# A change to a kernel

A Trainium2 kernel in Tile. Each change is traced through the code before it is run; then its result is given, and at the end why.

## The inputs

From the reference program:

~~~python
D_MODEL = 1024
BATCH = 1
SEQ = 1024
DEPTH = 2
A_WIDTH = D_MODEL // 2
A_GROUPS = 4
A_GROUP_DIM = A_WIDTH // A_GROUPS
CHUNK = 128
B_WIDTH = D_MODEL // 2
POOL_WINDOWS = (2, 4, 8, 16)
B_GROUP_DIM = B_WIDTH // len(POOL_WINDOWS)
HEAD_DIM = 64
C_HEADS = (3 * D_MODEL) // (8 * HEAD_DIM)
C_WIDTH = C_HEADS * 2 * HEAD_DIM
D_PATTERNS = ((128, 1), (512, 4), (2048, 16))
D_HEADS_PER_GROUP = D_MODEL // (4 * HEAD_DIM)
D_HEADS = D_HEADS_PER_GROUP * len(D_PATTERNS)
D_QKV_WIDTH = D_HEADS * HEAD_DIM
D_OUT_WIDTH = D_HEADS_PER_GROUP * HEAD_DIM
Q_BLOCK = 128
ROPE_THETA = 500000.0
ROPE_DIM = HEAD_DIM // 4
D_FF = 2816
CONV_WIDTH = 3
EPS = 1e-6
MAX_POS_OFFSET = 1024
kernel_name = "hybrid_gmlp_pool_diffattn_dilated_block"
~~~

The reference program's inputs, by name, type and shape:

~~~text
x: float32 [1, 1024, 1024]
positions: int32 [1, 1024]
norm_mix: float32 [2, 1024]
norm_ffn: float32 [2, 1024]
final_norm: float32 [1024]
even_w_in: float32 [1, 1024, 1536]
gmlp_v_gain: float32 [1, 512]
gmlp_w_s: float32 [1, 4, 128, 128]
gmlp_b_s: float32 [1, 4, 128]
pool_w: float32 [1, 4, 128, 128]
pool_scale: float32 [1, 512]
even_w_out: float32 [1, 1024, 1024]
odd_w_in: float32 [1, 1024, 4608]
lambda_q1: float32 [1, 64]
lambda_k1: float32 [1, 64]
lambda_q2: float32 [1, 64]
lambda_k2: float32 [1, 64]
subln_gain: float32 [1, 128]
odd_w_out: float32 [1, 1024, 1024]
ffn_w_up: float32 [2, 1024, 5632]
ffn_conv_w: float32 [2, 3, 1, 2816]
ffn_conv_b: float32 [2, 2816]
ffn_w_down: float32 [2, 2816, 1024]
~~~

## The kernel

This version passes the check below. Parts that the changes do not touch are left out, as marked.

~~~python
import functools
import math
from contextlib import ExitStack
import concourse.bass as bass
import concourse.tile as tile
from concourse import mybir
from concourse.masks import make_identity
from concourse._compat import with_exitstack
F32 = mybir.dt.float32
F32R = mybir.dt.float32r
I32 = mybir.dt.int32
AF = mybir.ActivationFunctionType
ALU = mybir.AluOpType
PSUM = bass.MemoryType.PSUM
DRAM = bass.MemoryType.DRAM
P = 128
D = 1024
S = 1024
KT = D // P
HF = 512
FF = 2816
NFF = FF // P
CHUNKS = (2, 4, 4, 4, 4, 4)
EPS = 1e-6
NEG = -1.0e30
LAMBDA_INIT = 0.8 - 0.6 * math.exp(-0.3)
ROPE_THETA = 500000.0
WINDOWS = (2, 4, 8, 16)
QK_C = (0, 1, 2, 3, 4, 5)
QK_D = (6, 7, 8, 9, 10, 11)
V_C = (12, 13, 14)
V_D = (15, 16, 17)
OUT_A = (6, 7, 0, 1, 2, 3)
OUT_B = (4, 5)
PC_MIX = (0, 8)
PC_FFN = (16, 24)
PC_FIN = 32
PC_VG = 40
PC_PS = 44
PC_SUB = 48
PC_CB = (49, 71)
PC_CW = (93, 159)
NPC = 225
CC_INV = 0
CC_SGN = 1
CC_CNT = 2
NCC = 2 + 15
NARROW = (18432 - 16512 - 512) // 4
@with_exitstack
def tile_block(
    ctx: ExitStack,
    tc: tile.TileContext,
    xT,
# ... lines 54 to 64 left out
    w_ooutb,
    w_up,
    w_dn,
    out,
):
    nc = tc.nc
    V, A, G, T = nc.vector, nc.scalar, nc.gpsimd, nc.tensor
    const = ctx.enter_context(tc.tile_pool(name="const", bufs=1))
    dram = ctx.enter_context(tc.tile_pool(name="dram", bufs=1, space=DRAM))
    wraw_p = ctx.enter_context(tc.tile_pool(name="wraw", bufs=2))
    wsp_p = ctx.enter_context(tc.tile_pool(name="wsp", bufs=4))
    hn_p = ctx.enter_context(tc.tile_pool(name="hn", bufs=1))
    ps_mm = ctx.enter_context(tc.tile_pool(name="ps_mm", bufs=2, space=PSUM))
    ident = const.tile([P, P], F32, name="ident")
    make_identity(nc, ident)
    narrow = const.tile([P, NARROW], F32, name="narrow")
# ... lines 81 to 88 left out
    def pcol(c):
        return prm_sb[:, c : c + 1]
    hph, hpl = (
        [[hn_p.tile([P, 2, HF], F32R, name=f"hp{x}_{m}_{h}") for h in range(2)] for m in range(KT // 2)] for x in "hl"
    )
    hnh, hnl = ([[t[k // 2][h][:, k % 2, :] for h in range(2)] for k in range(KT)] for t in (hph, hpl))
    h_dram = dram.tile([KT, P, S], F32, name="h_dram")
    y_dram = dram.tile([KT, P, S], F32, name="y_dram")
    u_dram = dram.tile([S, 3, 4, 66], F32, name="u_dram")
    a_dram = dram.tile([NFF, P, S], F32, name="a_dram")
    def w_tiles():
        return [wsp_p.tile([P, 1024], F32R, tag=f"w{x}", name=f"w{x}") for x in "hl"]
    class Weights:
        def __init__(self, src, ncol=2048):
            self.w = ncol // 2
            self.parts = []
            for i in range(2):
                raw = wraw_p.tile([P, self.w], F32, tag="raw", name="raw")
                nc.sync.dma_start(raw, src[:, i * self.w : (i + 1) * self.w])
                wh, wl = (t[:, : self.w] for t in w_tiles())
                A.copy(wh, raw)
                V.tensor_sub(wl, raw, wh.bitcast(F32))
                self.parts.append((wh, wl))
        def __call__(self, o, n):
            i, o = o // self.w, o % self.w
            return [t[:, o : o + n] for t in self.parts[i]]
    load_w = Weights
    ahead = {}
    def get_w(src, i, key, ncol=2048):
        return ahead.pop((key, i)) if (key, i) in ahead else load_w(src[i], ncol)
    def load_ahead(src, i, key, ncol=2048):
        ahead[key, i] = load_w(src[i], ncol)
    ps_turn = [0]
    def ps_acc(name):
        ps_turn[0] = (ps_turn[0] + 1) % 3
        if ps_turn[0]:
            return ps_mx.tile([P, HF], F32, tag="mx", name=name)
        return ps_mm.tile([P, HF], F32, tag="mm", name=name)
    def mm3(ps, lh, ll, rh, rl, first, last, more=False):
        T.matmul(ps, lh, rh, start=first, stop=False, skip_group_check=more)
        T.matmul(ps, lh, rl, start=False, stop=False, skip_group_check=more)
        T.matmul(ps, ll, rh, start=False, stop=last, skip_group_check=more)
    def proj_T(ps, w, c0, half, ncol=256, kts=None):
        kts = range(KT) if kts is None else kts
        n = len(kts)
        for i, kt in enumerate(kts):
            mm3(ps, *w(i * ncol + c0, P), hnh[kt][half], hnl[kt][half], i == 0, i == n - 1)
    def split(hi, lo, src):
        A.copy(hi, src)
        V.tensor_sub(lo, src, hi.bitcast(F32))
    def rsqrt(pool, y, v, n, wide=P):
        t = pool.tile([P, wide], F32, tag="rs_t", name="rs_t", bufs=1)
        t = t[:, :n]
        V.tensor_scalar(y.bitcast(I32), v.bitcast(I32), 1, None, op0=ALU.logical_shift_right)
        V.tensor_scalar(y.bitcast(I32), y.bitcast(I32), -1, 0x5F3759DF, op0=ALU.mult, op1=ALU.add)
        for _ in range(3):
            V.tensor_tensor(t, y, y, op=ALU.mult)
            V.scalar_tensor_tensor(t, t, -0.5, v, op0=ALU.mult, op1=ALU.mult)
            V.scalar_tensor_tensor(y, t, 1.5, y, op0=ALU.add, op1=ALU.mult)
    class Norm:
        def __init__(self, pool):
            self.pool = pool
            self.sums = {}
        def add(self, c0, kt, src):
            w = src.shape[-1]
            if kt == 0:
                self.sums[c0] = self.pool.tile([P, w], F32, tag="nsum", name="nsum", bufs=2)
                A.activation(self.sums[c0], src, AF.Square)
            else:
                sq = self.pool.tile([P, w], F32, tag="nsq", name="nsq", bufs=2)
                A.activation(sq, src, AF.Square)
                V.tensor_add(self.sums[c0], self.sums[c0], sq)
        def stats(self, c0):
            s = self.sums[c0]
            n = s.shape[-1] // P
            ps = ps_sm.tile([P, HF], F32, tag="sm", name="ps_n")
            for j in range(n):
                T.matmul(ps[:, j : j + 1], s[:, j * P : (j + 1) * P], ones, start=True, stop=True)
            v = self.pool.tile([P, P], F32, tag="n_v", name="n_v", bufs=2)
            y = self.pool.tile([P, P], F32, tag="n_y", name="n_y", bufs=2)
            V.tensor_scalar(v[:, :n], ps[:, :n], 1.0 / D, EPS, op0=ALU.mult, op1=ALU.add)
            rsqrt(self.pool, y[:, :n], v[:, :n], n)
            rb = self.pool.tile([P, n, P], F32, tag="nsq", name="n_rb", bufs=2)
            V.tensor_copy(rb, y[:, :n].unsqueeze(2).to_broadcast([P, n, P]))
            pb = ps_sm.tile([P, HF], F32, tag="sm", name="ps_b")
            for j in range(n):
                T.matmul(pb[:, j * P : (j + 1) * P], rb[:, j, :], ident, start=True, stop=True)
            return pb[:, : n * P], y
        def apply(self, c0, srcs, gcol):
            pb, _ = self.stats(c0)
            w = srcs[0].shape[-1]
            half, o = c0 // HF, c0 % HF
            for kt in range(KT):
                t = self.pool.tile([P, w], F32, tag="nt", name="n_t", bufs=2)
                V.scalar_tensor_tensor(t, srcs[kt], pcol(gcol + kt), pb, op0=ALU.mult, op1=ALU.mult)
                split(hnh[kt][half][:, o : o + w], hnl[kt][half][:, o : o + w], t)
    def rope_tables(cosT, sinT, ang, n, tmp):
        posi = n.bitcast(I32)
        for b in range(4):
            nc.sync.dma_start(posi[b * 32 : b * 32 + 32], pos[b % 2].partition_broadcast(32))
        V.tensor_copy(ang, posi)
        V.tensor_scalar(ang, ang, cst_sb[:, CC_INV : CC_INV + 1], None, op0=ALU.mult)
        magic = 12582912.0
        V.tensor_scalar(n, ang, 1.0 / (2 * math.pi), magic, op0=ALU.mult, op1=ALU.add)
        V.tensor_scalar(n, n, magic, None, op0=ALU.subtract)
        c1 = 6.28125
        c2 = 0.00193500518798828125
        c3 = 2 * math.pi - c1 - c2
        for c in (c1, c2, c3):
            V.scalar_tensor_tensor(ang, n, -c, ang, op0=ALU.mult, op1=ALU.add)
        pif = 3.1415925
        V.tensor_scalar(ang, ang, pif, -pif, op0=ALU.min, op1=ALU.max)
        A.activation(tmp, ang, AF.Abs)
        A.activation(sinT, ang, AF.Sin)
        A.activation(cosT, tmp, AF.Sin, bias=halfpi, scale=-1.0)
        V.tensor_scalar(sinT, sinT, cst_sb[:, CC_SGN : CC_SGN + 1], None, op0=ALU.mult)
    class FFN:
        def __init__(self, layer, stack):
            self.layer = layer
            hp = stack.enter_context(tc.tile_pool(name=f"ffh{layer}", bufs=1, reuse_waits="tile"))
            self.raw_p = stack.enter_context(tc.tile_pool(name=f"ffr{layer}", bufs=4, reuse_waits="tile"))
            self.np = tc.tile_pool(name=f"ffn{layer}", bufs=1, reuse_waits="tile")
            self.tile = lambda x, m, h, t: hp.tile([P, 2, HF], t, tag=f"{x}{m}{h}", name=f"{x}_{m}_{h}")
            self.H = self.blocks("h", F32)
            self.hT = self.rows(self.H)
            self.norm = Norm(self.np.__enter__())
            self.forms = {}
        def blocks(self, x, t):
            return [[self.tile(x, m, h, t) for h in range(2)] for m in range(KT // 2)]
        def rows(self, blocks):
            return [[blocks[k // 2][h][:, k % 2, :] for h in range(2)] for k in range(KT)]
        def add(self, kt, half, ps):
            h = self.hT[kt][half]
            V.tensor_tensor(h, ps, h, op=ALU.add)
            self.norm.add(half * HF, kt, h)
            nc.sync.dma_start(h_dram[kt, :, half * HF : (half + 1) * HF], h)
        def apply(self, half):
            pb, _ = self.norm.stats(half * HF)
            H = self.H
            if half == 0:
                self.X = self.blocks("x", F32R)
            X = self.X
# ... lines 231 to 238 left out
            def scaled(m):
                for kt in (2 * m, 2 * m + 1):
                    t = self.hT[kt][half]
                    V.scalar_tensor_tensor(t, t, pcol(PC_FFN[self.layer] + kt), pb, op0=ALU.mult, op1=ALU.mult)
            def put(name, m, src):
                hi, lo = self.B[name]
                split(hi[m], lo[m], src)
            if half == 0:
                for m in range(4):
                    scaled(m)
                    put("b11" if m < 2 else "b21", m % 2, H[m][0])
                return
            for m in range(2):
                scaled(m)
# ... lines 253 to 263 left out
            self.B["t4"] = [[self.tile("h", m, 1, F32R) for m in ms] for ms in ((0, 1), (2, 3))]
# ... lines 265 to 267 left out
        def raw(self, j):
            f = self.forms[j] = {}
            src = w_up[self.layer, j].rearrange("p (k x c) -> p k x c", x=2, c=P)
            for i, x in enumerate("ag"):
                f[x] = self.raw_p.tile([P, 1024], F32, tag="wr", name="wr")
                nc.sync.dma_start(f[x].rearrange("p (k c) -> p k c", c=P), src[:, :, i, :])
        def hi(self, j, n, src):
            t = self.forms[j][n] = [x[:, : src.shape[-1]] for x in w_tiles()] + [src]
            A.copy(t[0], src)
        def lo(self, j, n):
            h, l, src = self.forms[j][n]
            V.tensor_sub(l, src, h.bitcast(F32))
        def form(self, j, n, part):
            if part == 1:
                return self.lo(j, n)
            if n == 0:
                self.raw(j)
            f = self.forms[j]
            a, g = f["a"], f["g"]
            c0, c1 = slice(0, HF), slice(HF, S)
            if n == 0:
                self.hi(j, 0, a)
            elif n == 1:
                q = f["q"] = wraw_p.tile([P, 1024], F32, tag="raw", name="q")
                V.tensor_add(q[:, c0], g[:, c0], g[:, c1])
                V.tensor_add(q[:, c1], q[:, c0], a[:, c0])
                self.hi(j, 1, q)
            elif n == 2:
                q = f["q"]
                V.tensor_add(q[:, c0], a[:, c0], g[:, c0])
                V.tensor_add(q[:, c1], q[:, c1], a[:, c1])
                self.hi(j, 2, q)
            else:
                self.hi(j, 3, g[:, c1])
        def forms_of(self, j, n):
            self.form(j, n, 0)
            self.form(j, n, 1)
        def ahead(self, i):
            for j in range(2):
                self.forms_of(j, i)
        PRODUCTS = {
# ... lines 309 to 311 left out
        def product(self, j, n):
            st = self.st.setdefault(j, {})
            tile_n, block, b, opens = self.PRODUCTS[n]
            bank = {2: "y", 3: "z", 5: "z"}.get(n, "x")
            if opens:
                st[bank] = ps_mm.tile([P, HF], F32, tag="mm", name="ps_x") if n == 1 else ps_mx.tile(
                    [P, HF], F32, tag="mx", name=f"ps_{bank}")
            wh, wl, _ = self.forms[j][tile_n]
            bh, bl = self.B[b]
            for k in range(4):
                c = slice(block * HF + k * P, block * HF + (k + 1) * P)
                mm3(st[bank], wh[:, c], wl[:, c], bh[k // 2][:, k % 2, :], bl[k // 2][:, k % 2, :], opens and k == 0, k == 3, not opens)
            self.read(j, n, st)
        def read(self, j, n, st):
            ep = self.ep
            def copy(key, bank):
                st[key] = ep.tile([P, HF], F32, tag="sb", name=f"f_{key}", bufs=5)
                A.copy(st[key], st[bank])
            if n == 1:
                copy("x1", "x")
            elif n == 2:
                st["a"] = ep.tile([P, P + S], F32, tag="f_a", name="f_a", bufs=2)
                G.memset(st["a"][:, 0:2], 0.0)
                V.tensor_tensor(st["a"][:, 2 : 2 + HF], st["y"], st["x1"], op=ALU.add)
            elif n == 3:
                copy("z1", "z")
            elif n == 4:
                copy("u2", "x")
            elif n == 5:
                V.tensor_tensor(st["a"][:, 2 + HF : 2 + S], st["z"], st["u2"], op=ALU.add)
            elif n == 6:
                st["g1"] = ep.tile([P, HF], F32, tag="sb", name="f_g1", bufs=5)
                V.tensor_tensor(st["g1"], st["x"], st["z1"], op=ALU.add)
        def conv(self, j):
            st, a = self.st[j], self.st[j]["a"]
            cw = PC_CW[self.layer] + 3 * j
            acc = st["acc"] = self.H[j % 4][0].rearrange("p a b -> p (a b)")
            A.activation(acc, a[:, 2 : 2 + S], AF.Identity, bias=pcol(PC_CB[self.layer] + j), scale=pcol(cw + 2))
            V.scalar_tensor_tensor(acc, a[:, 1 : 1 + S], pcol(cw + 1), acc, op0=ALU.mult, op1=ALU.add)
            V.scalar_tensor_tensor(acc, a[:, 0:S], pcol(cw), acc, op0=ALU.mult, op1=ALU.add)
            A.activation(acc, acc, AF.Gelu_apprx_tanh)
        def gate(self, j):
            st = self.st.pop(j)
            acc = st["acc"]
            V.scalar_tensor_tensor(acc[:, :HF], acc[:, :HF], -1.0, st["x"], op0=ALU.mult, op1=ALU.mult)
            V.scalar_tensor_tensor(acc[:, HF:], acc[:, HF:], -1.0, st["g1"], op0=ALU.mult, op1=ALU.mult)
            nc.sync.dma_start(a_dram[j], acc)
        def up(self):
            self.st = {}
            both = (0, 1)
            for n in (1, 2):
                for j in both:
                    self.product(j, n)
            for j in both:
                self.forms_of(j, 2)
            for n in (3, 4):
                for j in both:
                    self.product(j, n)
            for j in both:
                self.forms_of(j, 3)
            for n in (5, 6):
                for j in both:
                    self.product(j, n)
                    if n == 5:
                        self.conv(j)
                    else:
                        self.forms_of(2, j)
            for j in both:
                self.product(j, 7)
                self.gate(j)
                self.forms_of(2, 2 + j)
            for j in range(2, NFF):
                nxt = j + 1 if j + 1 < NFF else None
                def form(n, part):
                    if nxt is not None:
                        self.form(nxt, n, part)
                self.product(j, 1)
                if j > 2:
                    self.form(j, 3, 1)
                self.product(j, 2)
                if j > 2:
                    self.gate(j - 1)
                form(0, 0)
                if nxt is None:
                    self.fetch(0)
                self.product(j, 4)
                form(0, 1)
                if nxt is None:
                    self.residual(0)
                self.product(j, 3)
                form(1, 0)
                self.product(j, 6)
                form(1, 1)
                if nxt is None:
                    self.residual(1)
                self.product(j, 5)
                form(2, 0)
                if nxt is None:
                    load_ahead(w_dn[self.layer], 0, f"dn{self.layer}")
                    self.fetch(1)
                self.product(j, 7)
                self.conv(j)
                form(2, 1)
                form(3, 0)
            self.gate(NFF - 1)
        FIRST = [sum(CHUNKS[:c]) for c in range(len(CHUNKS))]
        def residual(self, i):
            new = [[self.tile("x", m, h, F32) for h in range(2)] for m in (2 * i, 2 * i + 1)]
            self.xT = (self.xT if i else []) + [[t[:, k, :] for t in pair] for pair in new for k in range(2)]
            for kt in range(4 * i, 4 * i + 4):
                for half in range(2):
                    nc.sync.dma_start(self.xT[kt][half], h_dram[kt, :, half * HF : (half + 1) * HF])
        def fetch(self, c):
            if c >= len(CHUNKS):
                return
            for i in range(CHUNKS[c]):
                raw = self.raw_p.tile([P, 2, HF], F32, tag="wr", name="ar")
                nc.sync.dma_start(raw.rearrange("p a b -> p (a b)"), a_dram[self.FIRST[c] + i])
                split(hph[i][c % 2], hpl[i][c % 2], raw)
        def down(self, c, norm, after, follow):
# ... lines 432 to 434 left out
            ws = {}
            def mm(n, c0, w):
                wi = n * P // ncol
                if wi not in ws:
                    ws[wi] = get_w(w_dn[self.layer], tiles + wi, f"dn{self.layer}")
                ps = ps_acc("ps_d")[:, :w]
                half, o = c0 // HF, c0 % HF
# ... lines 442 to 445 left out
                h = self.xT[n][half][:, o : o + w]
                V.tensor_tensor(h, ps, h, op=ALU.add)
                if last:
                    norm.add(c0, n, h)
            if not last:
                for n in range(KT):
                    for half in range(2):
                        mm(n, half * HF, HF)
                return
            for c0, w in ((0, HF), (HF, HF)) if follow else ((0, HF), (HF, HF // 2), (HF + HF // 2, HF // 2)):
                for n in range(KT):
                    mm(n, c0, w)
                    if c0 == HF and n % 4 == 3 and follow:
                        load_ahead(*follow[n // 4])
                after(norm, c0, [self.xT[k][c0 // HF][:, c0 % HF : c0 % HF + w] for k in range(KT)])
        def run(self, after, follow=()):
            self.np.__exit__(None, None, None)
            with tc.tile_pool(name=f"ffe{self.layer}", bufs=1, reuse_waits="tile") as self.ep:
                self.up()
            with tc.tile_pool(name=f"ffm{self.layer}", bufs=1, reuse_waits="tile") as np_:
                norm = Norm(np_)
                for c in range(len(CHUNKS)):
                    if c > 0:
                        self.fetch(c + 1)
                    self.down(c, norm, after, follow)
    def out_proj(ff):
        for pair in range(2):
            ws = [get_w(w_eout, pair * 2 + i, "eout") for i in range(2)]
            for half in range(2):
                for i in range(2):
                    for n in range(2):
                        kt = (pair * 2 + i) * 2 + n
                        ps = ps_acc("ps_o")
                        proj_T(ps, ws[i], n * P, half)
                        ff.add(kt, half, ps)
                    if pair == 1 and half == 1:
                        ff.ahead(i)
                if pair == 1:
                    ff.apply(half)
    def odd_mixer():
        stack = ExitStack()
        with stack:
            ent = stack.enter_context
            qk_p = ent(tc.tile_pool(name="od_qk", bufs=2))
            st_p = ent(tc.tile_pool(name="od_st", bufs=1))
            op = ent(tc.tile_pool(name="od", bufs=1))
            wk = ent(tc.tile_pool(name="od_wk", bufs=2))
            sm = ent(tc.tile_pool(name="od_sm", bufs=4))
            ps_sc = ent(tc.tile_pool(name="ps_sc", bufs=3, space=PSUM))
            ps_sm = ent(tc.tile_pool(name="ps_s3", bufs=3, space=PSUM))
            cosT = op.tile([P, HF], F32, name="cosT")
            sinT = op.tile([P, HF], F32, name="sinT")
            rope_tables(cosT, sinT, *[wk.tile([P, HF], F32, tag="P", name=f"r_{x}", bufs=3) for x in range(3)])
            zm = op.tile([P, S], F32, name="zm")
# ... lines 500 to 502 left out
            band = op.tile([P, 256], F32, name="band")
# ... lines 504 to 508 left out
            band4 = op.tile([P, 256], F32, name="band4")
            kq = wk.tile([P, 256], I32, tag="sw", name="kq", bufs=2)
            G.iota(kq, pattern=[[1, 256]], base=256, channel_multiplier=-1)
            V.tensor_scalar(kq, kq, 3, None, op0=ALU.bitwise_and)
            V.tensor_copy(band4, kq)
            V.tensor_scalar(band4, band4, 1.0, NEG, op0=ALU.min, op1=ALU.mult)
            G.affine_select(out=band4[:, P:], in_=band4[:, P:], compare_op=ALU.is_ge, fill=NEG, base=0,
                            pattern=[[-1, P]], channel_multiplier=1)
            lb = wk.tile([P, 4, 64], F32, tag="o", name="lb")
            A.dma_start(lb, lams.partition_broadcast(P))
            ld = narrow[:, 266:268]
            lj = wk.tile([P, 2, 64], F32, tag="o", name="lj")
# ... lines 521 to 527 left out
            class Proj:
                def __init__(self, wi, perm):
                    self.perm = perm
                    self.w = get_w(w_oin, wi, "oin")
                    self.raws = [qk_p.tile([P, S], F32, tag=f"qk{c}", name=f"qk{c}") for c in range(2)]
                    self.rp = wk.tile([P, HF], F32, tag="rp", name="rp", bufs=1)
                def rows(self, c, half):
                    b = (c * 2 + half) * 32
                    return self.rp[b : b + 32], self.raws[c][48:80, half * HF : (half + 1) * HF]
                def half(self, half):
                    for c in range(2):
                        ps = ps_mm.tile([P, HF], F32, tag="mm", name="ps_qk")
                        proj_T(ps, self.w, c * P, half)
                        A.copy(self.raws[c][:, half * HF : (half + 1) * HF], ps)
                        nc.sync.dma_start(*self.rows(c, half))
                def rope(self):
                    rp = self.rp
                    sw = wk.tile([P, HF], F32, tag="sw", name="sw", bufs=2)
                    V.stream_shuffle(sw, rp, swap)
                    V.tensor_tensor(sw, sw, sinT, op=ALU.mult)
                    V.tensor_tensor(rp, rp, cosT, op=ALU.mult)
                    V.tensor_add(rp, rp, sw)
                    for c in range(2):
                        for half in range(2):
                            packed, own = self.rows(c, half)
                            nc.sync.dma_start(own, packed)
                def stacks(self):
                    qs = [st_p.tile([P, S], F32R, tag=f"qs{x}", name=f"qs{x}") for x in range(2)]
                    kh = [st_p.tile([P, S], F32R, tag=f"kh{x}", name=f"kh{x}") for x in range(2)]
                    kl = [st_p.tile([P, S], F32R, tag=f"kl{x}", name=f"kl{x}") for x in range(2)]
                    lo, hi = slice(0, 64), slice(64, 128)
                    q, k = self.raws
                    def vw(ap):
                        return ap.rearrange("p (l r) -> p r l", r=4) if self.perm else ap
                    def dst(ap):
                        return ap.rearrange("p (r l) -> p r l", r=4) if self.perm else ap
# ... lines 564 to 571 left out
            class Values:
                def __init__(self, wi, perm):
                    self.perm = perm
                    self.w = get_w(w_oin, wi, "oin")
                    self.v = [wk.tile([P, KT, P], F32, tag="v", name="v", bufs=4) for _ in range(2)]
                    if perm:
                        self.dram = dram.tile([S, 256], F32, tag="v_dram", name="v_dram", bufs=2)
                def half(self, half):
                    for p in range(2):
                        ps = ps_mm.tile([P, 2, 256], F32, tag="mm", name="ps_vv")
# ... lines 582 to 592 left out
                        vt = wk.tile([P, 2, 256], F32, tag="sw", name="vt", bufs=2)
# ... lines 594 to 600 left out
            def scores(sc, qs, kh, kl, qo, ko):
                q, k = qs[:, qo : qo + P], slice(ko, ko + sc.shape[-1])
                T.matmul(sc, q, kh[:, k], start=True, stop=False)
                T.matmul(sc, q, kl[:, k], start=False, stop=True)
            def dilated(g, jj, v, qs, kh, kl):
                perm = g > 0
                late = None
                for blk in range(8):
# ... lines 609 to 620 left out
                    us = sm.tile([P, 2, 66], F32, tag="us", name="us", bufs=4)
                    pt = wk.tile([P, 2, 256], F32, tag="P", name="pt", bufs=3)
                    for x in range(2):
                        sc = ps_sc.tile([P, HF], F32, tag="sc", name="sc_d")
# ... lines 625 to 633 left out
            def apply_d(g, jj, v, pt, us, nb, kb0, rows):
                tr = ps_sm.tile([P, 4, P], F32, tag="sm", name="tr_d")
# ... lines 636 to 638 left out
                at = wk.tile([P, 4, P], F32, tag="aT", name="at_d", bufs=3)
                V.tensor_copy(at[:, : 2 * nb, :], tr[:, : 2 * nb, :])
                av = ps_sm.tile([P, 2, P], F32, tag="sm", name="av_d")
# ... lines 642 to 648 left out
            def combine(t):
                uf = wk.tile([P, 3, 4, 66], F32, tag="P", name="uf", bufs=3)
                nc.sync.dma_start(uf, u_dram[t * P : (t + 1) * P])
                nmx, ssum = uf[:, :, :, 64], uf[:, :, :, 65]
                nm = sm.tile([P, 4], F32, tag="nm", name="nm", bufs=2)
                V.tensor_reduce(out=nm, in_=nmx.rearrange("p g h -> p h g"), op=ALU.min, axis=mybir.AxisListType.X)
                wg = sm.tile([P, 3, 4], F32, tag="wg", name="wg", bufs=2)
# ... lines 656 to 663 left out
                o = wk.tile([P, 4, 64], F32, tag="od", name="od_o", bufs=2)
# ... lines 665 to 667 left out
            def combined(t, o):
                tr = ps_sm.tile([P, 2, P], F32, tag="sm", name="tr_y")
                for x in range(2):
                    T.transpose(tr[:, x, :], o[:, x * 2 : x * 2 + 2, :].rearrange("p a b -> p (a b)"), ident)
                ys = wk.tile([P, 2, P], F32, tag="oj", name="ys", bufs=1)
                A.copy(ys, tr)
                nc.sync.dma_start(y_dram[6:8, :, t * P : (t + 1) * P].rearrange("x p t -> p x t"), ys)
            def differential(c, v, qs, kh, kl):
                late = []
                for half in range(2):
                    o_sb = wk.tile([P, 4, P], F32, tag="o", name="o_sb")
                    ssq = sm.tile([P, 8], F32, tag="ssq", name="ssq", bufs=2)
                    for q in range(4):
# ... lines 681 to 685 left out
                        for x in range(2):
                            pt = wk.tile([P, S], F32, tag="P", name="pt_c", bufs=3)
                            nmx = sm.tile([P, 2], F32, tag="nmx", name="nmx")
                            ssum = sm.tile([P, 1], F32, tag="ssum", name="ssum")
                            for ch in range(nch):
                                sc = ps_sc.tile([P, HF], F32, tag="sc", name="sc_c")
# ... lines 692 to 701 left out
                        cf = sm.tile([P, 1], F32, tag="cf", name="cf", bufs=3)
                        rs1 = sm.tile([P, 1], F32, tag="rs1", name="rs1")
# ... lines 704 to 715 left out
            def apply_c(v, i, a, rs1, o, ssq):
                av = ps_sm.tile([P, P], F32, tag="sm", name="av_c")
                for j0 in range(0, i + 1, 4):
                    n = min(4, i + 1 - j0)
                    tr = ps_sm.tile([P, 4, P], F32, tag="sm", name="tr_c")
                    for k in range(n):
                        T.transpose(tr[:, k, :], a[:, (j0 + k) * P : (j0 + k + 1) * P], ident)
                    at = wk.tile([P, 4, P], F32, tag="aT", name="at_c", bufs=3)
# ... lines 724 to 728 left out
                junk = wk.tile([P, P], F32, tag="oj", name="oj", bufs=1)
                A.activation(junk, av, AF.Square, scale=rs1, accum_out=ssq)
            def finish_c(c, half, o_sb, ssq):
                rst = sm.tile([P, 8], F32, tag="rst", name="rst", bufs=2)
# ... lines 733 to 735 left out
                tr = ps_sm.tile([P, 4, P], F32, tag="sm", name="tr_o")
# ... lines 737 to 739 left out
                y = wk.tile([P, HF], F32, tag="y", name="y", bufs=1)
# ... lines 741 to 761 left out
            def fetch_y(half):
                for kt in OUT_A[::2]:
                    yr = wraw_p.tile([P, 2, HF], F32, tag="raw", name="yr")
                    src = y_dram[kt : kt + 2, :, half * HF : (half + 1) * HF]
                    nc.sync.dma_start(yr, src.rearrange("k p t -> p k t"))
                    for x in range(2):
                        split(hnh[kt + x][half], hnl[kt + x][half], yr[:, x, :])
                load_ahead(w_oouta, half, "oouta", 1536)
            project(0)
            project(1)
            for n, (kind, a, b) in enumerate(items):
# ... lines 773 to 778 left out
                else:
                    differential(a * 2 + b, v, *stacks)
                late = None
                if n == 7:
                    for t in range(8):
                        nxt = combine(t)
                        if late is not None:
                            late()
                        late = nxt
                if n + 2 < len(items):
                    project(n + 2)
                if late is not None:
                    late()
                if n + 2 == len(items):
                    fetch_y(1)
            for pair in range(2):
                ws = [get_w(w_oouta, pair * 2 + i, "oouta", 1536) for i in range(2)]
                for half in range(2):
                    sl = slice(half * HF, (half + 1) * HF)
                    for n in range(4):
                        kt = pair * 4 + n
                        part = wk.tile([P, HF], F32, tag="sw", name="part", bufs=2)
                        nc.sync.dma_start(part, h_dram[kt, :, sl])
                        ps = ps_mm.tile([P, HF], F32, tag="mm", name="ps_o1")
                        proj_T(ps, ws[n // 2], n % 2 * P, half, kts=OUT_A)
                        V.tensor_tensor(part, ps, part, op=ALU.add)
                        nc.sync.dma_start(h_dram[kt, :, sl], part)
    banks = ExitStack()
    ps_mx = banks.enter_context(tc.tile_pool(name="ps_mx0", bufs=4, space=PSUM))
    ps_sm = banks.enter_context(tc.tile_pool(name="ps_sm0", bufs=2, space=PSUM))
    QT = HF // 2
    even = ExitStack()
    evr = even.enter_context(tc.tile_pool(name="ev_r", bufs=1))
    r_row = [evr.tile([P, HF], F32, name=f"r_row{h}") for h in range(2)]
    r_col = evr.tile([P, P], F32, name="r_col")[:, :KT]
    with ExitStack() as x0:
        xt = []
        for q in range(4):
            xp = x0.enter_context(tc.tile_pool(name=f"x{q}", bufs=1))
            xt.append([xp.tile([P, QT], F32, name=f"x_{q}_{kt}") for kt in range(KT)])
        nrm = Norm(x0.enter_context(tc.tile_pool(name="x_n", bufs=1)))
        for q in range(4):
            for kt in range(KT):
                nc.sync.dma_start(xt[q][kt], xT[kt, :, q * QT : (q + 1) * QT])
            if q < 2:
                load_ahead(w_ein, q, "ein")
        for q in range(4):
# ... lines 826 to 831 left out
            for kt in range(KT):
                nrm.add(q * QT, kt, xt[q][kt])
            pb, y = nrm.stats(q * QT)
            A.copy(r_row[half][:, sl], pb)
            V.tensor_copy(r_col[:, q * 2 : q * 2 + 2], y[:, :2])
    with tc.tile_pool(name="ev_v", bufs=1) as evv, tc.tile_pool(name="ev", bufs=1) as ev, tc.tile_pool(
        name="ev2", bufs=2
    ) as ev2:
        v_sb = evv.tile([P, KT, 512], F32, name="v_sb")
        yb = [ev.tile([P, S], F32, name=f"yb_{g}") for g in range(4)]
        ya = [ev.tile([P, S], F32, name=f"ya_{g}") for g in range(4)]
        wst = ev.tile([P, 4, P], F32, name="wst")
        bsb = ev.tile([P, 4, P], F32, name="bsb")
        pwr = ev.tile([P, 4, P], F32, name="pwr")
        pwh = ev.tile([P, 4, P], F32R, name="pwh")
        pwl = ev.tile([P, 4, P], F32R, name="pwl")
# ... lines 848 to 868 left out
        vs = ev.tile([P, P], F32, name="vs")[:, :8]
        vy = ev.tile([P, P], F32, name="vy")[:, :8]
        for t in range(KT):
            junk = ev2.tile([P, 512], F32, tag="junk", name="junk")
# ... lines 873 to 877 left out
        PADW = 16
        for c in range(2):
            w = load_w(w_ein[2 + c])
            for n in range(2):
                g = c * 2 + n
                win = WINDOWS[g]
                xp = ev2.tile([P, P + S], F32, tag="xp", name="xp")[:, : PADW + S]
# ... lines 885 to 892 left out
                while sh < win:
                    nx = ev2.tile([P, P + S], F32, tag="pw", name="pw")[:, : PADW + S]
# ... lines 895 to 898 left out
                pooled = ev2.tile([P, S], F32, tag="pl", name="pl", bufs=1)
                ph = ev2.tile([P, S], F32R, tag="ph", name="ph", bufs=1)
                pl_ = ev2.tile([P, S], F32R, tag="plo", name="plo", bufs=1)
# ... lines 902 to 906 left out
                for half in range(2):
                    sl = slice(half * HF, (half + 1) * HF)
                    ps = ps_sm.tile([P, HF], F32, tag="sm", name="ps_pw")
                    mm3(ps, pwh[:, g, :], pwl[:, g, :], ph[:, sl], pl_[:, sl], True, True)
                    V.tensor_scalar(yb[g][:, sl], ps, pcol(PC_PS + g), None, op0=ALU.mult)
        for half in range(2):
            for g in range(4):
                ps = ps_sm.tile([P, HF], F32, tag="sm", name="ps_mx")
# ... lines 915 to 925 left out
        for half in range(2):
            sl = slice(half * HF, (half + 1) * HF)
            for g in range(4):
                ps = ps_acc("ps_u")
                proj_T(ps, wu[g // 2], (g % 2) * P, half)
                gu = ev2.tile([P, HF], F32, tag="junk", name="gu")
                V.tensor_tensor(gu, ps, r_row[half], op=ALU.mult)
                A.activation(gu, gu, AF.Gelu_apprx_tanh)
                V.tensor_tensor(ya[g][:, sl], ya[g][:, sl], gu, op=ALU.mult)
                if half == 1 and g % 2 == 1:
                    load_ahead(w_eout, g // 2, "eout")
            for g in range(4):
                split(hnh[4 + g][half], hnl[4 + g][half], yb[g][:, sl])
            for g in range(4):
                split(hnh[g][half], hnl[g][half], ya[g][:, sl])
    even.close()
    def after0(nrm, c0, hs):
        nrm.apply(c0, hs, PC_MIX[1])
        for kt in range(KT):
            nc.sync.dma_start(h_dram[kt, :, c0 : c0 + HF], hs[kt])
    with ExitStack() as stack:
        ff = FFN(0, stack)
        for half in range(2):
            for kt in range(KT):
                nc.sync.dma_start(ff.hT[kt][half], xT[kt, :, half * HF : (half + 1) * HF])
        out_proj(ff)
        ff.run(after0, follow=[(w_oin, QK_D[0], "oin"), (w_oin, V_D[0], "oin")])
    banks.close()
    odd_mixer()
    def after1(nrm, c0, hs):
        pb, _ = nrm.stats(c0)
        for kt in range(KT):
            V.scalar_tensor_tensor(hs[kt], hs[kt], pcol(PC_FIN + kt), pb, op0=ALU.mult, op1=ALU.mult)
            nc.sync.dma_start(out[kt, :, c0 : c0 + hs[kt].shape[-1]], hs[kt])
    with ExitStack() as stack:
        ps_mx = stack.enter_context(tc.tile_pool(name="ps_mx1", bufs=4, space=PSUM))
        ps_sm = stack.enter_context(tc.tile_pool(name="ps_sm1", bufs=2, space=PSUM))
        ff = FFN(1, stack)
        for half in range(2):
            for kt in range(KT):
                nc.sync.dma_start(ff.hT[kt][half], h_dram[kt, :, half * HF : (half + 1) * HF])
        w = load_w(w_ooutb)
        for half in range(2):
            for kt in range(KT):
                ps = ps_acc("ps_o2")
                proj_T(ps, w, kt * P, half, ncol=S, kts=OUT_B)
                ff.add(kt, half, ps)
            ff.ahead(half)
            ff.apply(half)
        ff.run(after1)
def _tiles(w, ncol):
    k, n = w.shape
    return w.reshape(k // P, P, n // ncol, ncol).transpose(2, 1, 0, 3).reshape(n // ncol, P, k // P * ncol)
def _layout(i):
    import numpy as np
    r = {}
    r["xT"] = i["x"][0].T.reshape(KT, P, S)
    r["pos"] = i["positions"].reshape(2, HF).astype(np.int32)
    def col(v):
        return v.reshape(-1, P).T
    cols = [col(i["norm_mix"][0]), col(i["norm_mix"][1]), col(i["norm_ffn"][0]), col(i["norm_ffn"][1]),
            col(i["final_norm"]), col(i["gmlp_v_gain"][0]), col(i["pool_scale"][0]), col(i["subln_gain"][0])]
# ... lines 988 to 1027 left out
_ORDER = ["xT", "pos", "prm", "cst", "lams", "w_ein", "ws_t", "b_s", "pool_w", "w_eout", "w_oin", "w_oouta", "w_ooutb", "w_up", "w_dn"]
def kernel(**inputs):
# ... lines 1030 to 1034 left out
    args = [nc.dram_tensor(f"in_{n}", arrays[n].shape, mybir.dt.from_np(arrays[n].dtype), kind="ExternalInput").ap()
            for n in _ORDER]
    out = nc.dram_tensor("out_t", (KT, P, S), F32, kind="ExternalOutput").ap()
# ... lines 1038 to 1043 left out
~~~

## The check

Each version is built for the chip and then run in the instruction-level simulator with its race detector on. The run must end, and the outputs must be finite and agree with the reference within bounds. A version can fail by a data race, a semaphore race, a deadlock, NaN or inf, wrong values, a read of memory that it has not written, or a refusal by the build. The simulator fills memory that was never written with NaN and refuses most reads of bytes that still belong to an earlier tile. Tile gives a tile its slot at its first write; tiles of one tag take their slots in the order in which the code first writes them, while other ready work may be reordered; a deadlock over slots is found when the kernel is built.

## Change 1, to the kernel above

~~~diff
--- before.py
+++ after.py
@@ -69,12 +69,14 @@
 ):
     nc = tc.nc
     V, A, G, T = nc.vector, nc.scalar, nc.gpsimd, nc.tensor
-    const = ctx.enter_context(tc.tile_pool(name="const", bufs=1))
-    dram = ctx.enter_context(tc.tile_pool(name="dram", bufs=1, space=DRAM))
-    wraw_p = ctx.enter_context(tc.tile_pool(name="wraw", bufs=2))
-    wsp_p = ctx.enter_context(tc.tile_pool(name="wsp", bufs=4))
-    hn_p = ctx.enter_context(tc.tile_pool(name="hn", bufs=1))
-    ps_mm = ctx.enter_context(tc.tile_pool(name="ps_mm", bufs=2, space=PSUM))
+    def pool(name, **kw):
+        return tc.tile_pool(name=name, reuse_waits="tile", **kw)
+    const = ctx.enter_context(pool(name="const", bufs=1))
+    dram = ctx.enter_context(pool(name="dram", bufs=1, space=DRAM))
+    wraw_p = ctx.enter_context(pool(name="wraw", bufs=2))
+    wsp_p = ctx.enter_context(pool(name="wsp", bufs=4))
+    hn_p = ctx.enter_context(pool(name="hn", bufs=1))
+    ps_mm = ctx.enter_context(pool(name="ps_mm", bufs=2, space=PSUM))
     ident = const.tile([P, P], F32, name="ident")
     make_identity(nc, ident)
     narrow = const.tile([P, NARROW], F32, name="narrow")
@@ -205,9 +207,9 @@
     class FFN:
         def __init__(self, layer, stack):
             self.layer = layer
-            hp = stack.enter_context(tc.tile_pool(name=f"ffh{layer}", bufs=1, reuse_waits="tile"))
-            self.raw_p = stack.enter_context(tc.tile_pool(name=f"ffr{layer}", bufs=4, reuse_waits="tile"))
-            self.np = tc.tile_pool(name=f"ffn{layer}", bufs=1, reuse_waits="tile")
+            hp = stack.enter_context(pool(name=f"ffh{layer}", bufs=1))
+            self.raw_p = stack.enter_context(pool(name=f"ffr{layer}", bufs=4))
+            self.np = pool(name=f"ffn{layer}", bufs=1)
             self.tile = lambda x, m, h, t: hp.tile([P, 2, HF], t, tag=f"{x}{m}{h}", name=f"{x}_{m}_{h}")
             self.H = self.blocks("h", F32)
             self.hT = self.rows(self.H)
@@ -267,10 +269,11 @@
                 put("t4", m, H[m + 2][0])
         def raw(self, j):
             f = self.forms[j] = {}
-            src = w_up[self.layer, j].rearrange("p (k x c) -> p k x c", x=2, c=P)
             for i, x in enumerate("ag"):
                 f[x] = self.raw_p.tile([P, 1024], F32, tag="wr", name="wr")
-                nc.sync.dma_start(f[x].rearrange("p (k c) -> p k c", c=P), src[:, :, i, :])
+                nc.sync.dma_start(f[x].rearrange("p (k c) -> p k c", c=P), self.columns(j, i))
+        def columns(self, j, i):
+            return w_up[self.layer, j].rearrange("p (k x c) -> p k x c", x=2, c=P)[:, :, i, :]
         def hi(self, j, n, src):
             t = self.forms[j][n] = [x[:, : src.shape[-1]] for x in w_tiles()] + [src]
             A.copy(t[0], src)
@@ -280,7 +283,7 @@
         def form(self, j, n, part):
             if part == 1:
                 return self.lo(j, n)
-            if n == 0:
+            if j not in self.forms or n == 1 and j in self.early:
                 self.raw(j)
             f = self.forms[j]
             a, g = f["a"], f["g"]
@@ -302,9 +305,17 @@
         def forms_of(self, j, n):
             self.form(j, n, 0)
             self.form(j, n, 1)
+        early = (2, 3)
         def ahead(self, i):
-            for j in range(2):
-                self.forms_of(j, i)
+            for j in (2 * i, 2 * i + 1):
+                if j not in self.early:
+                    self.forms_of(j, 0)
+                    continue
+                a = wraw_p.tile([P, 1024], F32, tag="raw", name="a")
+                nc.sync.dma_start(a.rearrange("p (k c) -> p k c", c=P), self.columns(j, 0))
+                self.forms[j] = {}
+                self.hi(j, 0, a)
+                self.lo(j, 0)
         PRODUCTS = {
             1: (0, 0, "b11", True), 2: (0, 1, "b21", True), 3: (1, 0, "d", True), 4: (1, 1, "e", False),
             5: (2, 1, "b22", False), 6: (2, 0, "t3", False), 7: (3, 0, "t4", False),
@@ -314,8 +325,7 @@
             tile_n, block, b, opens = self.PRODUCTS[n]
             bank = {2: "y", 3: "z", 5: "z"}.get(n, "x")
             if opens:
-                st[bank] = ps_mm.tile([P, HF], F32, tag="mm", name="ps_x") if n == 1 else ps_mx.tile(
-                    [P, HF], F32, tag="mx", name=f"ps_{bank}")
+                st[bank] = self.banks.pop(0)
             wh, wl, _ = self.forms[j][tile_n]
             bh, bl = self.B[b]
             for k in range(4):
@@ -333,12 +343,14 @@
                 st["a"] = ep.tile([P, P + S], F32, tag="f_a", name="f_a", bufs=2)
                 G.memset(st["a"][:, 0:2], 0.0)
                 V.tensor_tensor(st["a"][:, 2 : 2 + HF], st["y"], st["x1"], op=ALU.add)
+                self.banks.append(st["y"])
             elif n == 3:
                 copy("z1", "z")
             elif n == 4:
                 copy("u2", "x")
             elif n == 5:
                 V.tensor_tensor(st["a"][:, 2 + HF : 2 + S], st["z"], st["u2"], op=ALU.add)
+                self.banks.append(st["z"])
             elif n == 6:
                 st["g1"] = ep.tile([P, HF], F32, tag="sb", name="f_g1", bufs=5)
                 V.tensor_tensor(st["g1"], st["x"], st["z1"], op=ALU.add)
@@ -354,14 +366,22 @@
             st = self.st.pop(j)
             acc = st["acc"]
             V.scalar_tensor_tensor(acc[:, :HF], acc[:, :HF], -1.0, st["x"], op0=ALU.mult, op1=ALU.mult)
+            self.banks.append(st["x"])
             V.scalar_tensor_tensor(acc[:, HF:], acc[:, HF:], -1.0, st["g1"], op0=ALU.mult, op1=ALU.mult)
             nc.sync.dma_start(a_dram[j], acc)
         def up(self):
             self.st = {}
+            self.banks = [ps_mm.tile([P, HF], F32, tag="mm", name=f"ps_u{i}") for i in range(2)]
+            self.banks += [ps_mx.tile([P, HF], F32, tag="mx", name=f"ps_u{i + 2}") for i in range(4)]
             both = (0, 1)
-            for n in (1, 2):
-                for j in both:
-                    self.product(j, n)
+            for j in both:
+                self.product(j, 1)
+                self.product(j, 2)
+            for j in both:
+                self.forms_of(j, 1)
+            for j in self.early:
+                self.product(j, 1)
+                self.product(j, 2)
             for j in both:
                 self.forms_of(j, 2)
             for n in (3, 4):
@@ -374,8 +394,8 @@
                     self.product(j, n)
                     if n == 5:
                         self.conv(j)
-                    else:
-                        self.forms_of(2, j)
+                    elif j == 1:
+                        self.forms_of(2, 1)
             for j in both:
                 self.product(j, 7)
                 self.gate(j)
@@ -383,12 +403,14 @@
             for j in range(2, NFF):
                 nxt = j + 1 if j + 1 < NFF else None
                 def form(n, part):
-                    if nxt is not None:
+                    if nxt is not None and not (n == 0 and nxt in self.early):
                         self.form(nxt, n, part)
-                self.product(j, 1)
+                if j not in self.early:
+                    self.product(j, 1)
                 if j > 2:
                     self.form(j, 3, 1)
-                self.product(j, 2)
+                if j not in self.early:
+                    self.product(j, 2)
                 if j > 2:
                     self.gate(j - 1)
                 form(0, 0)
@@ -460,9 +482,9 @@
                 after(norm, c0, [self.xT[k][c0 // HF][:, c0 % HF : c0 % HF + w] for k in range(KT)])
         def run(self, after, follow=()):
             self.np.__exit__(None, None, None)
-            with tc.tile_pool(name=f"ffe{self.layer}", bufs=1, reuse_waits="tile") as self.ep:
+            with pool(name=f"ffe{self.layer}", bufs=1) as self.ep:
                 self.up()
-            with tc.tile_pool(name=f"ffm{self.layer}", bufs=1, reuse_waits="tile") as np_:
+            with pool(name=f"ffm{self.layer}", bufs=1) as np_:
                 norm = Norm(np_)
                 for c in range(len(CHUNKS)):
                     if c > 0:
@@ -486,13 +508,13 @@
         stack = ExitStack()
         with stack:
             ent = stack.enter_context
-            qk_p = ent(tc.tile_pool(name="od_qk", bufs=2))
-            st_p = ent(tc.tile_pool(name="od_st", bufs=1))
-            op = ent(tc.tile_pool(name="od", bufs=1))
-            wk = ent(tc.tile_pool(name="od_wk", bufs=2))
-            sm = ent(tc.tile_pool(name="od_sm", bufs=4))
-            ps_sc = ent(tc.tile_pool(name="ps_sc", bufs=3, space=PSUM))
-            ps_sm = ent(tc.tile_pool(name="ps_s3", bufs=3, space=PSUM))
+            qk_p = ent(pool(name="od_qk", bufs=2))
+            st_p = ent(pool(name="od_st", bufs=1))
+            op = ent(pool(name="od", bufs=1))
+            wk = ent(pool(name="od_wk", bufs=2))
+            sm = ent(pool(name="od_sm", bufs=4))
+            ps_sc = ent(pool(name="ps_sc", bufs=3, space=PSUM))
+            ps_sm = ent(pool(name="ps_s3", bufs=3, space=PSUM))
             cosT = op.tile([P, HF], F32, name="cosT")
             sinT = op.tile([P, HF], F32, name="sinT")
             rope_tables(cosT, sinT, *[wk.tile([P, HF], F32, tag="P", name=f"r_{x}", bufs=3) for x in range(3)])
@@ -804,19 +826,19 @@
                         V.tensor_tensor(part, ps, part, op=ALU.add)
                         nc.sync.dma_start(h_dram[kt, :, sl], part)
     banks = ExitStack()
-    ps_mx = banks.enter_context(tc.tile_pool(name="ps_mx0", bufs=4, space=PSUM))
-    ps_sm = banks.enter_context(tc.tile_pool(name="ps_sm0", bufs=2, space=PSUM))
+    ps_mx = banks.enter_context(pool(name="ps_mx0", bufs=4, space=PSUM))
+    ps_sm = banks.enter_context(pool(name="ps_sm0", bufs=2, space=PSUM))
     QT = HF // 2
     even = ExitStack()
-    evr = even.enter_context(tc.tile_pool(name="ev_r", bufs=1))
+    evr = even.enter_context(pool(name="ev_r", bufs=1))
     r_row = [evr.tile([P, HF], F32, name=f"r_row{h}") for h in range(2)]
     r_col = evr.tile([P, P], F32, name="r_col")[:, :KT]
     with ExitStack() as x0:
         xt = []
         for q in range(4):
-            xp = x0.enter_context(tc.tile_pool(name=f"x{q}", bufs=1))
+            xp = x0.enter_context(pool(name=f"x{q}", bufs=1))
             xt.append([xp.tile([P, QT], F32, name=f"x_{q}_{kt}") for kt in range(KT)])
-        nrm = Norm(x0.enter_context(tc.tile_pool(name="x_n", bufs=1)))
+        nrm = Norm(x0.enter_context(pool(name="x_n", bufs=1)))
         for q in range(4):
             for kt in range(KT):
                 nc.sync.dma_start(xt[q][kt], xT[kt, :, q * QT : (q + 1) * QT])
@@ -834,7 +856,7 @@
             pb, y = nrm.stats(q * QT)
             A.copy(r_row[half][:, sl], pb)
             V.tensor_copy(r_col[:, q * 2 : q * 2 + 2], y[:, :2])
-    with tc.tile_pool(name="ev_v", bufs=1) as evv, tc.tile_pool(name="ev", bufs=1) as ev, tc.tile_pool(
+    with pool(name="ev_v", bufs=1) as evv, pool(name="ev", bufs=1) as ev, pool(
         name="ev2", bufs=2
     ) as ev2:
         v_sb = evv.tile([P, KT, 512], F32, name="v_sb")
@@ -958,8 +980,8 @@
             V.scalar_tensor_tensor(hs[kt], hs[kt], pcol(PC_FIN + kt), pb, op0=ALU.mult, op1=ALU.mult)
             nc.sync.dma_start(out[kt, :, c0 : c0 + hs[kt].shape[-1]], hs[kt])
     with ExitStack() as stack:
-        ps_mx = stack.enter_context(tc.tile_pool(name="ps_mx1", bufs=4, space=PSUM))
-        ps_sm = stack.enter_context(tc.tile_pool(name="ps_sm1", bufs=2, space=PSUM))
+        ps_mx = stack.enter_context(pool(name="ps_mx1", bufs=4, space=PSUM))
+        ps_sm = stack.enter_context(pool(name="ps_sm1", bufs=2, space=PSUM))
         ff = FFN(1, stack)
         for half in range(2):
             for kt in range(KT):
~~~

### Trace

1. The diff, hunk by hunk.
   - Helper `pool(name, **kw)` adds `reuse_waits="tile"` to const, dram, wraw, wsp, hn, ps_mm. Later hunks do the same for the odd mixer, the even mixer, ps_mx0/1, ps_sm0/1 and the FFN pools.
   - `columns(j, i)` replaces the local `src` in `raw`.
   - `form`: `raw` is called if `j not in self.forms or n == 1 and j in self.early`.
   - `early = (2, 3)`; `ahead(i)` now makes form 0 of j = 0, 1 (i = 0) and of j = 2, 3 (i = 1). The latter reads through a `wraw_p` tile, tag "raw".
   - `product` takes banks from the list `self.banks`; `read` and `gate` append them back.
   - `up` creates six PSUM tiles (2 "mm", 4 "mx") and runs products 1 and 2 of j = 0, 1, then form 1 of j = 0, 1, then products 1 and 2 of j = 2, 3, before form 2 and products 3 onward.
   - `elif j == 1: self.forms_of(2, 1)`, and guards that skip form 0 and products 1, 2 for early j in the main loop.

2. Is the helper legal everywhere? `name`, `bufs` and `space` pass through. `Norm.__init__(self, pool)` and `rsqrt(pool, ...)` shadow the name only locally, with a pool object as intended. Inside `FFN` and `odd_mixer` the closure name is the helper. What exactly `reuse_waits` does is not stated by the Trainium skill; the name appears with the same value on the FFN pools. No fault can be drawn from it.

3. Are there enough PSUM banks? [128, 512] fp32 is 2 KiB per partition, one bank. ps_mm 2 + ps_mx 4 + ps_sm 2 = 8, and the Trainium skill's PSUM page gives 8 banks. The six `ps_u` tiles fit exactly their pools' slots. They follow the `ps_acc` tiles, whose readers (`ff.add`) do not depend on `up`.

4. Do weight slots run out? Tags "wh" and "wl" have 4 slots each. `ahead(0)` takes two pairs after the last use of `ws[0]`, `ahead(1)` two after `ws[1]`. On entry to `up` the four pairs are (0,0), (1,0), (2,0), (3,0). Products 1 and 2 of j = 0, 1 both use tile 0 (`1: (0, 0, ...)`, `2: (0, 1, ...)`), so they free two pairs for (0,1), (1,1). Products 1 and 2 of j = 2, 3 then free two more for (0,2), (1,2). Those matmuls need only the pairs, `self.B` and banks, so this tag advances as long as the banks do.

5. Are raw slots adequate? `wr` has 4 slots: a and g of j = 0, 1. The early tiles use tag "raw" (2 slots), read by `hi` and `lo` and then free; the q tiles of j = 0, 1 take them next. `forms_of(2, 1)` calls `raw(2)`, which replaces `forms[2]` after products 1 and 2 of j = 2 were already emitted, so losing entry 0 is harmless. Its `wr` tiles replace a and g of j = 0. Form 2 reads the last of a, and form 3 reads g; both are emitted before, at `forms_of(j, 3)`. The lo part of form 3 reads g too, also earlier. That closes.

6. Bank rotation by hand, numbering the tiles 0 to 5, list [0,1,2,3,4,5].
   - product(0,1) pops 0 (x0). product(0,2) pops 1 (y0), `read` appends 1: [2,3,4,5,1].
   - product(1,1) pops 2 (x1). product(1,2) pops 3 (y1), appends 3: [4,5,1,3].
   - product(2,1) pops 4 (x2). product(2,2) pops 5 (y2), appends 5: [1,3,5].
   - product(3,1) pops 1 (x3). product(3,2) pops 3 (y3), appends 3: [5,3].
   - product(0,3) opens z and pops 5. product(1,3) pops 3.
   The list is handed back in Python at emission. The ordering on the chip comes from the tile dependencies: z of j = 0 may overwrite bank 5 only after the read of y2, and z of j = 1 may overwrite bank 3 only after the read of y3.

7. What does the read of y2 need? The lines under `n == 2`:
   `st["a"] = ep.tile([P, P + S], F32, tag="f_a", name="f_a", bufs=2)`
   `G.memset(st["a"][:, 0:2], 0.0)`
   `V.tensor_tensor(st["a"][:, 2 : 2 + HF], st["y"], st["x1"], op=ALU.add)`.
   Tag "f_a" has two slots, and the diff leaves that line as context. Call the tiles a0 to a3 by j. a0 and a1 get their slots at the memsets of j = 0 and 1. The memset of a2 is its first write and needs the release of a0 or a1. The memset of a3 follows in tag order.

8. When is a0 released? Its readers are in `conv(0)`: `A.activation(acc, a[:, 2 : 2 + S], ...)` and two `V.scalar_tensor_tensor` lines. `conv(0)` is emitted after product(0,5). It reads columns up to 2 + S, whose upper half is written only by `V.tensor_tensor(st["a"][:, 2 + HF : 2 + S], st["z"], st["u2"], op=ALU.add)` under `n == 5`. So a0 cannot be released before z of j = 0 has been produced.
   The same holds for a1 with `conv(1)` and z of j = 1.

9. Does the chain close on itself? z of j = 0 is in bank 5. product(0,3) writes bank 5 with start set, after y2 there has been read. The read of y2 is the add into a2. a2 needs a slot, hence the end of `conv(0)` or `conv(1)`. `conv(0)` needs product(0,5), which accumulates into z of j = 0, in bank 5 after product(0,3). That is a cycle: a2 → conv(0) → z0 → bank 5 → read of y2 → a2.

10. Can the other slot break it? `conv(1)` needs z of j = 1, in bank 3 after the read of y3. That read is the add into a3, first written after a2 in the tag's order. So the a1 route also waits for a2. Could reordering of ready work help? Both waits are true data or slot dependencies, not queue positions: moving product(0,3) ahead would destroy y2 before its add. No spare bank helps either, since the bank is bound to the tile in Python: bank 5 is the popped entry.

11. Did the earlier code avoid this? There only j = 0 and 1 ran products 1 and 2 before conv(0), so exactly two f_a tiles were live. Product 1 and 2 of j = 2 came after both convs in the loop. The new early products make four live f_a tiles against two slots.

12. Is tag "sb" (5 slots) another obstacle? The x1 tiles of j = 0, 1 free after their adds; those of j = 2, 3 stay held. Three slots remain for z1 of j = 0, 1 and u2, which adds pressure but is secondary to the cycle.

13. Weighing. No operand, shape or space refusal appears from the printed lines, and no unwritten read precedes this point. The cycle in steps 7 to 10 holds on every schedule, through printed lines only, and arises already in layer 0. The forecast is that the build finds instructions waiting for each other over the f_a slots and banks 5 and 3.

Verdict before the run: it deadlocks (chance of passing: 3 in 100).

### Result

The version deadlocked.

~~~text
DeadlockException: Deadlock detected!
Tile f_a_2442 (needed by I-2443, InstMemset from kernel.py::344) is waiting for a slot of tag 'f_a' (without tag= or offset=, a tile's tag is its name) of pool 'ffe0' (bufs=2); all of that tag's slots are held by f_a_2370, f_a_2399.
Tile x_0_0_5084 (needed by I-5088, InstDMACopy from kernel.py::445) is waiting for a slot of tag 'x00' of pool 'ffh0' (bufs=1); all of that tag's slots are held by x_0_0_2095.
Tile x_1_0_5086 (needed by I-5092, InstDMACopy from kernel.py::445) is waiting for a slot of tag 'x10' of pool 'ffh0' (bufs=1); all of that tag's slots are held by x_1_0_2097.
Tile x_0_1_5085 (needed by I-5089, InstDMACopy from kernel.py::445) is waiting for a slot of tag 'x01' of pool 'ffh0' (bufs=1); all of that tag's slots are held by x_0_1_2096.
Tile x_1_1_5087 (needed by I-5093, InstDMACopy from kernel.py::445) is waiting for a slot of tag 'x11' of pool 'ffh0' (bufs=1); all of that tag's slots are held by x_1_1_2098.
Tile x_2_0_5124 (needed by I-5128, InstDMACopy from kernel.py::445) is waiting for a slot of tag 'x20' of pool 'ffh0' (bufs=1); all of that tag's slots are held by x_2_0_2099.
Tile x_3_0_5126 (needed by I-5132, InstDMACopy from kernel.py::445) is waiting for a slot of tag 'x30' of pool 'ffh0' (bufs=1); all of that tag's slots are held by x_3_0_2101.
Tile x_2_1_5125 (needed by I-5129, InstDMACopy from kernel.py::445) is waiting for a slot of tag 'x21' of pool 'ffh0' (bufs=1); all of that tag's slots are held by x_2_1_2100.
Tile x_3_1_5127 (needed by I-5133, InstDMACopy from kernel.py::445) is waiting for a slot of tag 'x31' of pool 'ffh0' (bufs=1); all of that tag's slots are held by x_3_1_2102.
Tile wr_2691 (needed by I-2692, InstDMACopy from kernel.py::274) is waiting for a slot of tag 'wr' (without tag= or offset=, a tile's tag is its name) of pool 'ffr0' (bufs=4); all of that tag's slots are held by wr_2181, wr_2189, wr_2612, wr_2614.
[cut]
~~~

## Trying a fix

Steps 7 to 10 found it: `f_a_2442` is a2, and the holders `f_a_2370` and `f_a_2399` are a0 and a1. The repair must free the y banks without an f_a slot; `self.H[j][0]`, idle until `conv(j)`, takes the early sums. The printed message is cut.

~~~diff
--- before.py
+++ after.py
@@ -341,7 +341,9 @@
                 copy("x1", "x")
             elif n == 2:
-                st["a"] = ep.tile([P, P + S], F32, tag="f_a", name="f_a", bufs=2)
-                G.memset(st["a"][:, 0:2], 0.0)
-                V.tensor_tensor(st["a"][:, 2 : 2 + HF], st["y"], st["x1"], op=ALU.add)
+                if j in self.early:
+                    V.tensor_tensor(self.H[j][0][:, 0, :], st["y"], st["x1"], op=ALU.add)
+                else:
+                    self.window(st)
+                    V.tensor_tensor(st["a"][:, 2 : 2 + HF], st["y"], st["x1"], op=ALU.add)
                 self.banks.append(st["y"])
             elif n == 3:
@@ -355,4 +357,7 @@
                 st["g1"] = ep.tile([P, HF], F32, tag="sb", name="f_g1", bufs=5)
                 V.tensor_tensor(st["g1"], st["x"], st["z1"], op=ALU.add)
+        def window(self, st):
+            st["a"] = self.ep.tile([P, P + S], F32, tag="f_a", name="f_a", bufs=2)
+            G.memset(st["a"][:, 0:2], 0.0)
         def conv(self, j):
             st, a = self.st[j], self.st[j]["a"]
@@ -410,5 +415,8 @@
                 if j > 2:
                     self.form(j, 3, 1)
-                if j not in self.early:
+                if j in self.early:
+                    self.window(self.st[j])
+                    V.tensor_copy(self.st[j]["a"][:, 2 : 2 + HF], self.H[j][0][:, 0, :])
+                else:
                     self.product(j, 2)
                 if j > 2:
~~~

The reads of y2 and y3 now need only an sb tile and a block of H, so banks 5 and 3 come free and both convolutions can finish before a2 and a3 are first written. No space is added, and sb holds at most four tiles through products 3 and 4. The blocks already serve as `acc` for j = 2 and 3. What remains is a later slot fault that the first one hid, or a reader of H in a left-out line. Chance of passing: 80 in 100.

The patched version passed the check.

The pass confirms that the early sums can leave banks 5 and 3 without an f_a slot; it was not run on a chip. The patch cures the fault, and keeps the early products at the price of one added copy per early j. "The repair must free the y banks without an f_a slot" is too strong: two more f_a slots would also break the cycle, if they fit, which was not tried. The forecast left open a reader of H in a left-out line.

## Why change 1 failed

The rule, from the code and the given slot order: a tile's wait for a slot must not depend on work that needs a bank whose last read writes that same tile. Before the change, both convolutions were emitted ahead of products 1 and 2 of j = 2, so no third `f_a` tile stood between the first two and their release, and no bank was handed on by a Python list.

On a chip. The build stops while the instructions are being ordered, so no program exists and nothing reaches a chip.

The trace in hindsight. Steps 7 to 10 decided it, by the real cause; the message confirms the `f_a` half, and the bank half comes from the code. Step 5 is false at "Its `wr` tiles replace a and g of j = 0". Form 2 is the last reader of a and form 3 of g, so both a tiles come free first. The step also places both forms at `forms_of(j, 3)`, while form 2 is emitted earlier, at `forms_of(j, 2)`. The id spacing fits: the held `wr_2181` and `wr_2189` are likely the g tiles of j = 0 and 1, while `wr_2612` and `wr_2614` are likely the a and g of `raw(2)`, in the two a slots. The fault does not rest on it. Step 1 is false where it counts the FFN pools among those to which the helper adds `reuse_waits="tile"`: they had it before the change, so nothing changes there. Step 12's "sb" pressure is not named in the printed part of the message; the patched version keeps that tag at 5 slots and passes, since the early adds no longer wait and so release their x1 tiles. The deciding steps rested on printed lines.

To carry over. When products are moved ahead of the code that releases their output tiles, and PSUM banks are recycled through a Python list, count the live tiles of each tag and check whether a recycled bank's last reader itself waits for a slot that the bank's next user must free.
